# A change to a kernel

A Trainium2 kernel in raw Bass. Each change is traced through the code before it is run; then its result is given, and at the end why.

## The inputs

From the reference program:

~~~python
D_MODEL = 1024
BATCH = 1
SEQ = 256
DEPTH = 2
HEAD_DIM = 64
ROPE_THETA = 10000.0
RET_HEADS = 4
RET_DK = 64
RET_DV = 64
RET_CHUNK = 128
SWA_Q_HEADS = 6
SWA_KV_HEADS = 2
SWA_WINDOW = 128
SWA_BLOCK = 128
MLA_HEADS = 6
MLA_Q_RANK = 384
MLA_KV_RANK = 256
MLA_NOPE = 64
MLA_ROPE = 32
MLA_V = 64
MLA_BLOCK = 128
RET_W = RET_HEADS * RET_DV
SWA_W = SWA_Q_HEADS * HEAD_DIM
MLA_W = MLA_HEADS * MLA_V
D_MIX = RET_W + SWA_W + MLA_W
IN_SIZES = (
    RET_HEADS * RET_DK,
    RET_HEADS * RET_DK,
    RET_W,
    RET_W,
    SWA_Q_HEADS * HEAD_DIM,
    SWA_KV_HEADS * HEAD_DIM,
    SWA_KV_HEADS * HEAD_DIM,
    MLA_Q_RANK,
    MLA_KV_RANK,
    MLA_ROPE,
)
IN_COLS = sum(IN_SIZES)
N_EXPERTS = 16
N_GROUPS = 4
EXPERTS_PER_GROUP = N_EXPERTS // N_GROUPS
TOP_K = 2
D_EXPERT = 256
DEEPNORM_ALPHA = (2 * DEPTH) ** 0.25
DEEPNORM_BETA = (8 * DEPTH) ** -0.25
LN_EPS = 1e-5
RMS_EPS = 1e-6
NEG_INF = -1e30
N_HEADS = 8
N_KV_HEADS = 2
GQA_GROUP = N_HEADS // N_KV_HEADS
def setup_inputs(seed=0):
    out = dict(first_inputs(seed))
    for name, value in second_inputs(seed + 1).items():
        if name != "x":
            out[name + "_2"] = value
    return out
def setup_inputs(seed=0):
    import zlib
    import numpy as np
    out = dict(_drawn_inputs(seed))
    spreads = {}
    factors = {'ret_gn_w': 8.0,
     'swa_sinks': 8.0,
     'mla_q_norm_w': 5.607,
     'mla_kv_norm_w': 5.541,
     'b_gate_2': 8.0,
     'attn_sink_2': 23.925}
    for name, (base, spread) in spreads.items():
        noise = np.random.default_rng([zlib.crc32(name.encode()), seed]).standard_normal(out[name].shape)
        drawn = base * np.exp(spread * noise) if base else spread * noise
        out[name] = __import__('jax').numpy.asarray(drawn.astype(out[name].dtype))
    for name, factor in factors.items():
        out[name] = (out[name] * factor).astype(out[name].dtype)
    return out
~~~

## The kernel

This version passes the check below. Parts that the changes do not touch are left out, as marked.

~~~python
# ... lines 1 to 3 stand in the diff
from contextlib import ExitStack
F32 = mybir.dt.float32
F32R = mybir.dt.float32r
I32 = mybir.dt.int32
ACT = mybir.ActivationFunctionType
ALU = mybir.AluOpType
AX = mybir.AxisListType
P = 128
T = 256
NC = T // P
D = 1024
DK = D // P
DEPTH = 2
ALPHA = (2 * DEPTH) ** 0.25
LN_EPS, RMS_EPS, NEG = 1e-5, 1e-6, -1e30
# ... lines 19 to 29 left out
AQ, AK, AV, PP, GA, GB, IN2 = 0, 512, 640, 768, 1280, 2304, 3328
AH, AG = 8, 2
NU2 = 2816 // FE
# ... lines 33 to 38 stand in the diff
S1_UQ, S1_UKV, S1_RQ, S1_OUT = 6, 8, 10, 14
S1 = S1_OUT + 4
MOE_RING, MOE_FIRST, MOE_OWN = 3 * RING + 5, 2, 2
# ... lines 42 to 112 left out
CONSTANTS, COMMON, PER_BLOCK = _constants()
# ... lines 114 to 137 left out
    def __init__(self, sem, per_layer, first=0):
        self.sem, self.per_layer, self.first = sem, per_layer, first
    def after(self, l, n):
        return l * self.per_layer + (n + self.first)
def program(nc, a, out):
    ctx = ExitStack()
    with ctx:
# ... lines 145 to 154 left out
        op_hi = sb("op_hi", [P, DK, T], F32R)
        op_lo = sb("op_lo", [P, DK, T], F32R)
# ... lines 157 to 160 left out
        const = sb("const", [P, COMMON])
        per_block = sb("per_block", [P, PER_BLOCK])
        table = sb("table", [P, 2, D])
# ... lines 164 to 210 left out
        ident = c("ident")
# ... lines 212 to 258 left out
        ssq, mla_rstd = take(4), take(4)
        negm, rsum = take(16), take(16)
        es, dsink = take(16), take(16)
# ... lines 262 to 267 stand in the diff
        biased = take(32).rearrange("p (c e) -> p c e", c=NC)
        order = take(32).rearrange("p (g n) -> p g n", g=8)
        gscore, ghot = take(8), take(8)
# ... lines 271 to 276 left out
        bank = [ctx.enter_context(nc.psum_tensor(f"bank{i}", [P, 512], F32)) for i in range(8)]
        TPB = 4
# ... lines 279 to 281 left out
        def by_quarter(ch, h, k):
            return bank[(6, 7, 0, 1)[2 * h + k // 2]][:, (k % 2) * P:(k % 2) * P + P]
        def ybank(ch, n):
            return bank[2 * ch + n]
# ... lines 286 to 297 left out
        part_hi, part_lo = signal("part_hi"), signal("part_lo")
        first_ss, first_rstd = signal("first_ss"), signal("first_rstd")
        moe_in = [signal(f"moe_in{i}", 32 * moe_uses(i)) for i in range(0, MOE_RING + MOE_FIRST, 2)]
        F = {}
        for name, n, first in (
# ... lines 303 to 309 left out
            ("mix_c0", 2, 0), ("ln_var", 4, 0), ("ln_rstd", 4, 0), ("ln1", 4, 0), ("table", 64, 0),
            ("sums_out", 4, 0), ("xT_a", 4, 0), ("logit", 8, 0), ("logit_out", 2, 0), ("folded", 2, 0), ("logits", 1, 0), ("routed", 1, 0),
            ("hot", 1, 0), ("counted", 1, 0), ("ranked", 1, 0), ("sized", 1, 0), ("in_slot", 2, 0), ("xs_hi", 4, 0), ("xs_lo0", 2, 0), ("xs_lo", 2, 0),
            ("gathered", 2 * DK, 0), ("xg_a", 4, 0), ("xg_d", 12, 0), ("gates", 1, 0), ("slot", PAIRS, 0), ("of_slot", PAIRS, 0),
# ... lines 314 to 319 stand in the diff
        for name, n, first in (
            ("x_ready", 12, 2), ("cur", 1, 0), ("opT", 16, 0), ("op_hi", 16, 0), ("op_lo", 16, 0),
# ... lines 322 to 336 left out
        def split_hi(act, raw_count, number, slot, first=HALF, second=HALF, parts=(0, 1)):
            for i, (r, h) in enumerate(halves((raw[slot], whi[slot]), first, second)):
# ... lines 339 to 343 left out
                nc.scalar.activation(h, r, ACT.Copy).then_inc(hi_made.sem, 1)
        def split_lo(dve, number, slot, first=HALF, second=HALF, parts=(0, 1), on=nc.vector):
            for i, (r, h, o) in enumerate(halves((raw[slot], whi[slot], wlo[slot]), first, second)):
# ... lines 347 to 349 left out
                on.tensor_tensor(o, r, h.bitcast(F32), ALU.subtract).then_inc(lo_made.sem, 1)
# ... lines 351 to 354 left out
        def moe_done(engine, l, s, layers_ago=0):
            done = F["done_b" if s % 2 else "done_a"]
            engine.wait_ge(done.sem, done.after(l, s // 2 + 1 - layers_ago * (MOE // 2)))
# ... lines 358 to 366 left out
        def _(sp):
            sp.dma_start(ident, a["constants"][:, 0:P]).then_inc(ident_in.sem, 16)
# ... lines 369 to 432 left out
                    sp.wait_ge(F["x_ready"].sem, F["x_ready"].after(l, 0))
                    sp.dma_start(table[:, i, :], a[name][bass.ds(l, 1), :].to_broadcast([P, D])).then_inc(F["table"].sem, 16)
# ... lines 435 to 450 left out
                    sp.wait_ge(F["ln1"].sem, F["ln1"].after(l, 4))
                    sp.dma_start(table[:, i, :], a[name][bass.ds(l, 1), :].to_broadcast([P, D])).then_inc(F["table"].sem, 16)
# ... lines 453 to 487 left out
                sp.wait_ge(G["x_ready"].sem, G["x_ready"].after(l, 0))
# ... lines 489 to 504 left out
            for ch in range(NC):
                for nh, done in enumerate((final_a, final_d) if ch == 0 else (final_d, final_a)):
                    sp.wait_ge(done.sem, ch + 1)
                    cols_of = slice(512 * nh, 512 * nh + 512)
# ... lines 509 to 511 left out
        def _(pool):
# ... lines 513 to 528 left out
                pool.sem_inc(F["x_ready"].sem, 1)
# ... lines 530 to 539 left out
            def rotate(x1, x2, cos, sin, t1, t2):
                tt = nc.gpsimd.tensor_tensor
# ... lines 542 to 555 left out
                pool.wait_ge(F["proj"].sem, F["proj"].after(l, 6))
# ... lines 557 to 576 left out
                pool.wait_ge(F["proj"].sem, F["proj"].after(l, 8))
# ... lines 578 to 597 left out
                    pool.wait_ge(F["ln_var"].sem, F["ln_var"].after(l, n + 1))
                    nc.gpsimd.tensor_tensor(lrstd[:, n % 2:n % 2 + 1], lve[:, n % 2:n % 2 + 1], half[:, 0:1], ALU.pow).then_inc(F["ln_rstd"].sem, 1)
# ... lines 600 to 603 left out
                pool.wait_ge(F["x_ready"].sem, F["x_ready"].after(DEPTH, 2 * ch - 2))
                pool.sem_inc(G["x_ready"].sem, 1)
# ... lines 606 to 612 left out
            for l in range(DEPTH):
# ... lines 614 to 616 left out
                pool.wait_ge(G["proj"].sem, G["proj"].after(l, 4))
# ... lines 618 to 626 left out
                pool.drain()
# ... lines 628 to 633 left out
        def _(pe):
            pe.wait_ge(ident_in.sem, 16)
            def wait(S, name, l, n):
                pe.wait_ge(S[name].sem, S[name].after(l, n))
# ... lines 638 to 644 left out
            def slab(number, slot, n, tiles, dst, opening, closing, c0_signal=None, hi=op_hi, lo=op_lo, before=None, paired=False, first_half=False):
                if not first_half:
                    slab_ready(number)
                for ch in range(NC):
# ... lines 649 to 661 left out
                    if ch == 0 and c0_signal is not None:
                        i.then_inc(c0_signal.sem, 1)
                i.then_inc(slab_done.sem, 1)
            def transposes_c(S, ch, ready, place=lambda ch, h, k: bank[TPB + 2 * ch + h][:, k * P:k * P + P], halves_of=range(2)):
                for h in halves_of:
                    ready(h)
                    for k in range(4):
                        o = (4 * h + k) * P
                        i = nc.tensor.transpose(place(ch, h, k), x[:, ch, o:o + P], ident)
                    i.then_inc(S["opT"].sem, 1)
# ... lines 672 to 677 stand in the diff
                        at = (slot + s) % RING
# ... lines 679 to 689 stand in the diff
                            continue
                        for k in range(4):
                            t = 4 * s + k
                            before(ch, t)
                            tok = slice(ch * P, ch * P + P)
                            w = tile_pair(at, k) if paired else tile(at, 512, 2, k, 0, 512)
                            i = products(dst(ch), op_hi[:, t, tok], op_lo[:, t, tok], *w, t == 0, t == DK - 1)
# ... lines 697 to 730 left out
            def units(S, l, base, per_layer, j0, count, n0, before, parts, between=None, paired=True):
# ... lines 732 to 737 left out
                wait(S, "a", l, 2 * n0 + 1)
                unit_up(num(j0 + 2), (j0 + 2) % RING, S["h_c0"], None, paired,
                        between=lambda: unit_transposes(S, l, 0, n0 + 1))
# ... lines 741 to 753 left out
            class Jobs:
# ... lines 755 to 762 left out
                def done(self, i):
# ... lines 764 to 773 left out
            for l in range(DEPTH):
                jobs = Jobs(F, l, RELEASE1)
                num = lambda j: slab_number(0, S1, l, j)
                def x_transposed(ch, halves_of=range(2)):
                    def ready(h):
                        if l > 0:
                            wait(F, "x_ready", l, 2 * ch + h - 3)
                        elif h == 0:
                            pe.wait_ge(x_in[ch].sem, 16)
                    transposes_c(F, ch, ready, halves_of=halves_of)
                def x_ready(*turns):
                    def before(ch, t):
                        for h, turn in enumerate(turns):
                            if (ch, t) == turn:
                                x_transposed(1, (h,))
                        if t % 4 == 0:
                            wait(F, "op_lo", l, 2 * ch + t // 4 + 1)
                    return before
                def block1(b, j, before=None, halves=range(2), first_half=False):
                    n = BLOCKS1[b][1]
                    at = 2 * (b % 2)
# ... lines 795 to 809 stand in the diff
                nc.tensor.transpose(bank[7][:, 0:n], rows_of[:, :], ident[0:n, 0:n]).then_inc(F["cols"].sem, 1)
                wait(F, "proj", l, 4)
                for t in range(5):
                    o = CQ + t * P
                    for ch in range(NC):
                        i = nc.tensor.transpose(bank[4 + t // 2][:, (t % 2) * T + ch * P:(t % 2) * T + ch * P + P], proj[:, ch, o:o + P], ident)
# ... lines 816 to 946 left out
                        i.then_inc(F["opT"].sem, 1)
# ... lines 948 to 1016 left out
                done = ("done_a", "done_b")
# ... lines 1018 to 1104 left out
                def all_down(p):
                    w = expert_slabs(down_slab(p))
                    wait(F, "aT_out", l, p + 1)
                    for e in range(2):
# ... lines 1109 to 1114 left out
                        i.then_inc(F[done[e]].sem, 1)
# ... lines 1116 to 1139 left out
                def general():
# ... lines 1141 to 1155 left out
                    pe.drain()
# ... lines 1157 to 1164 left out
                nc.switch_bb(f"joined{l}")
                far.append((general, branch))
            for l in range(DEPTH):
# ... lines 1168 to 1173 stand in the diff
                        pe.wait_ge(part_lo.sem, 2 * ch + t // 4 + 1)
                    if t % 4 == 2:
                        wait(G, "op_lo", l, 2 * ch + t // 4 + 1)
                def transposes_h(h, banks, part):
                    for n in (2 * h, 2 * h + 1):
                        for ch in range(NC):
                            if n == 2 * h:
                                wait(G, "x_ready", l, part + ch + 1)
                            for k in range(2):
                                o = (2 * n + k) * P
                                i = nc.tensor.transpose(bank[banks + n][:, k * T + ch * P:k * T + ch * P + P], x[:, ch, o:o + P], ident)
                        i.then_inc(G["opT"].sem, 1)
                def pairs_ready(n0, banks=None, part=None):
                    def before(ch, t):
                        if ch == 0 and t % 2 == 0:
                            wait(G, "op_lo", l, n0 + t // 2 + 1)
                        if banks is not None and ch == 1 and t == 0:
# ... lines 1191 to 1198 stand in the diff
                units(G, l, BASE2, S2, 0, NU2, 0, first_ready, by_half, lambda: transposes_h(0, TPB, 0))
                def block2(b, j, at, before=None):
                    for h in range(2):
                        slab(num(j + h), (j + h) % RING, 512, range(4 * h, 4 * h + 4), lambda ch: bank[at + ch][:, :],
                             h == 0, h == 1, G["q_c0"] if h else None, before=before)
                block2(0, S2_Q, 0, pairs_ready(4, TPB, 2))
# ... lines 1205 to 1280 left out
                        i.then_inc(G["opT"].sem, 1)
# ... lines 1282 to 1313 left out
        def _(act):
            def wait(S, name, l, n):
                act.wait_ge(S[name].sem, S[name].after(l, n))
# ... lines 1317 to 1321 left out
            def units_hi(S, l, base, per_layer, j0, count, n0, col, more=True, second=lambda: None):
# ... lines 1323 to 1327 left out
                def silu(u, last_slab, chunks=range(NC), of=lambda ch: bank[HB + ch]):
                    for ch in chunks:
                        if ch == 0:
                            wait(S, "h_c0", l, u + (n0 + 1))
                        else:
                            act.wait_ge(slab_done.sem, last_slab + 1 + RING)
                        nc.scalar.activation(sg[:, ch, :], of(ch)[:, 0:FE], ACT.Silu,
                                             scale=1.0 if col is None else col(ch)).then_inc(S["sg"].sem, 1)
# ... lines 1336 to 1340 left out
                def hi_part(n, to=act_hi):
                    wait(S, "aT", l, n)
                    nc.scalar.activation(to.rearrange("p f t -> p (f t)"), bank[AB][:, :], ACT.Copy).then_inc(S["a_hi"].sem, 1)
                def unit(u):
                    hi_part(u + n0)
# ... lines 1346 to 1351 left out
                unit(count - 1)
                hi_part(n0 + count, last_hi)
# ... lines 1354 to 1359 stand in the diff
                    nc.scalar.activation(hi[:, 4 * h:4 * h + 4, ch * P:ch * P + P], bank[banks + 2 * ch + h][:, :].rearrange("p (k t) -> p k t", k=4),
                                         ACT.Copy).then_inc(S["op_hi"].sem, 1)
            for l in range(DEPTH):
                def block_out(b, j):
                    c0, n = BLOCKS1[b]
                    at = 2 * (b % 2)
                    for ch in range(NC):
# ... lines 1367 to 1370 left out
                        nc.scalar.activation(proj[:, ch, c0:c0 + n], bank[at + ch][:, 0:n], ACT.Copy).then_inc(F["proj"].sem, 1)
                def copies(dst, n0, count0):
                    for n, (d, rows, width) in enumerate(dst):
                        wait(F, "job", l, n0 + n + 1)
                        nc.scalar.activation(d, bank[4 + (n0 + n) % 4][0:rows, 0:width], ACT.Copy).then_inc(F["copied"].sem, 1)
# ... lines 1376 to 1386 left out
                def mix_hi(n, job, t0, nt, scales=None):
# ... lines 1388 to 1391 left out
                    else:
                        for k in range(nt):
                            i = nc.scalar.activation(op_hi[:, t0 + k, :], b[:, k * T:k * T + T], ACT.Copy, scale=scales[:, k:k + 1])
                    i.then_inc(F["mix_hi"].sem, 1)
                if l == 0:
                    act.wait_ge(slab_done.sem, 1)
                    act.wait_ge(raw_in[0][0].sem, 16)
                    for h, made in enumerate((first_hi, hi_made)):
                        tile_of = slice(512 * h, 512 * h + 512)
                        nc.scalar.activation(whi[0][:, tile_of], raw[0][:, tile_of], ACT.Copy).then_inc(made.sem, 1)
                        operand_hi_c(F, l, h, TPB, ((0, h),))
                    hi1(0, 0, (1,))
# ... lines 1404 to 1410 stand in the diff
                block_out(0, 0)
                hi1(l, 4)
                block_out(1, 2)
                hi1(l, 5)
                for n, (c0, w) in enumerate(((CQ, 384), (CKV, 256))):
                    for ch in range(NC):
                        act.drain()
                        nc.scalar.activation(rot1[:, 0:w], proj[:, ch, c0:c0 + w], ACT.Square, accum_out=ss_raw1[:, 2 * n + ch:2 * n + ch + 1]).then_inc(F["ss_raw"].sem, 1)
                wait(F, "cur", l, 1)
                for n, tiles in enumerate(((0, 1), (2, 3), (4,))):
# ... lines 1421 to 1429 left out
                for h in range(2):
                    act.wait_ge(slab_done.sem, slab_number(0, S1, l, S1_UQ + h) + 1 + RING)
                    for ch in range(NC):
                        nc.scalar.activation(proj[:, ch, MQ + 288 * h:MQ + 288 * h + 288], bank[2 + 4 * h + ch][:, 0:288], ACT.Copy,
                                             scale=mla_rstd[:, ch:ch + 1]).then_inc(F["mla_q"].sem, 1)
                    hi1(l, 9 + h)
                act.wait_ge(slab_done.sem, slab_number(0, S1, l, S1_UKV + 1) + 1 + RING)
                for h in (1, 0):
                    for ch in range(NC):
# ... lines 1439 to 1441 left out
                        for d, s in ((kd, kv[:, :, 0:MN]), (vd, kv[:, :, MN:128])):
                            nc.scalar.activation(d, s, ACT.Copy, scale=mla_rstd[:, 2 + ch:3 + ch]).then_inc(F["mla_kv"].sem, 1)
# ... lines 1444 to 1454 left out
                for n, h in enumerate(MLA_ORDER):
                    wait(F, "job", l, AT1["T_mla"] + n + 1)
                    nc.scalar.activation(mla_t[0:MD, h:h + MH + 1:MH, :], bank[4 + (AT1["T_mla"] + n) % 4][0:MD, :].rearrange("p (n t) -> p n t", n=2),
                                         ACT.Copy).then_inc(F["copied"].sem, 1)
# ... lines 1459 to 1485 left out
                def sums_out(ch, nh):
# ... lines 1487 to 1490 left out
                    nc.scalar.activation(sums_of[:, ch, 512 * nh:512 * nh + 512], ybank(ch, nh)[:, :], ACT.Copy).then_inc(F["sums_out"].sem, 1)
# ... lines 1492 to 1507 left out
                wait(F, "ln1", l, 4)
# ... lines 1509 to 1511 left out
                for k in range(0, DK, 2):
                    wait(F, "gathered", l, k + 1)
                    nc.scalar.activation(by_expert(xg[:, 0, k, :]), in_bank(gather_bank(k)[:, :]), ACT.Copy).then_inc(F["xg_a"].sem, 1)
# ... lines 1515 to 1521 left out
                def down_hi(p, nh):
# ... lines 1523 to 1528 left out
                    nc.scalar.activation(pair_y[p][0][:, 512 * nh:512 * nh + 512], bank[6 + nh][:, :], ACT.Copy, scale=slot_gates[:, p:p + 1]).then_inc(F["y_hi"].sem, 1)
                with act.If(size > SEATS):
                    for n in range(4):
                        wait(F, "turned", l, n + 1)
                        ch, h = n // 2, n % 2
                        nc.scalar.activation(xT2[:, 4 * h:4 * h + 4, ch * P:ch * P + P], bank[4 + n][:, :].rearrange("p (k t) -> p k t", k=4),
                                             ACT.Copy).then_inc(F["xT2"].sem, 1)
# ... lines 1536 to 1545 left out
                with act.Else():
                    act.sem_inc(F["xT2"].sem, 4)
                    for p in range(PAIRS):
# ... lines 1549 to 1553 left out
                        for n in range(2 * NC):
                            r, o = slice(SEATS * n, SEATS * n + SEATS), P + 2 * p + n % 2
                            nc.scalar.activation(slot_gates[r, p:p + 1], bank[5][r, o:o + 1], ACT.Copy)
                        nc.scalar.activation(of_slot[p], bank[5][:, 0:P], ACT.Copy).then_inc(F["of_slot"].sem, 1)
                        for nh in range(2) if p else ():
                            down_hi(p - 1, nh)
# ... lines 1560 to 1565 stand in the diff
                        act.drain()
                        if stage == 0:
                            wait(G, "x_ready", l, 0)
                        nc.scalar.activation(proj[:, ch, GA:GA + D], x[:, ch, :], ACT.Square, accum_out=ss_raw2[:, ch:ch + 1]).then_inc(G["ss_raw"].sem, 1)
                def operand_hi_k(stage, banks=TPB):
                    for n in range(4):
                        wait(G, "opT", l, (0, 4, 12)[stage] + n + 1)
                        for k in range(2):
                            t = 2 * n + k
                            i = nc.scalar.activation(op_hi[:, t, :], bank[banks + n][:, k * T:k * T + T], ACT.Copy,
                                                     scale=cur2[:, 8 * stage + t:8 * stage + t + 1])
                        i.then_inc(G["op_hi"].sem, 1)
                def column(ch):
                    return rms2[:, ch:ch + 1]
# ... lines 1580 to 1593 stand in the diff
                            moe_done(act, DEPTH, last_use(WHI_SLOT[2]), 1)
                            hi2(l, 2)
                    act.wait_ge(first_rstd.sem, 1)
# ... lines 1597 to 1607 left out
                def block_out(b, j, c0, n, at):
                    for ch in range(NC):
# ... lines 1610 to 1613 left out
                        nc.scalar.activation(proj[:, ch, c0:c0 + n], bank[at + ch][:, 0:n], ACT.Copy, scale=column(ch)).then_inc(G["proj"].sem, 1)
                def copies(dst, n0):
                    for n, (d, width) in enumerate(dst):
                        wait(G, "job", l, n0 + n + 1)
                        nc.scalar.activation(d, bank[4 + (n0 + n) % 4][:, 0:width], ACT.Copy).then_inc(G["copied"].sem, 1)
# ... lines 1619 to 1682 left out
            def square(part, ch, o, n, to):
                act.wait_ge(G["x_ready"].sem, G["x_ready"].after(DEPTH - 1, 8 + part))
                act.drain()
                nc.scalar.activation(proj[:, ch, GA + o:GA + o + n], x[:, ch, o:o + n], ACT.Square, accum_out=ss_raw2[:, to:to + 1]).then_inc(G["ss_raw"].sem, 1)
# ... lines 1687 to 1689 left out
            for ch, nh in ((0, 0), (1, 1)):
# ... lines 1691 to 1693 left out
                nc.scalar.activation(v, v, ACT.Copy, scale=rms2[:, ch:ch + 1]).then_inc(final_a.sem, 1)
        @block.vector
        def _(dve):
            tt, ts, stt = nc.vector.tensor_tensor, nc.vector.tensor_scalar, nc.vector.scalar_tensor_tensor
            def wait(S, name, l, n):
                dve.wait_ge(S[name].sem, S[name].after(l, n))
# ... lines 1700 to 1705 left out
            def units_lo(S, l, base, per_layer, j0, count, n0, col):
                def ahead(j_fixed, u, parts=(0, 1)):
                    split_lo(dve, l * per_layer + u * 3 + (base + j_fixed), j_fixed % RING, parts=parts)
                def activations(u, chunks=range(NC), of=lambda ch: bank[HB + ch]):
                    for ch in chunks:
                        wait(S, "sg", l, u * 2 + (2 * n0 + ch + 1))
                        stt(out=av[:, ch, :], in0=of(ch)[:, FE:2 * FE], scalar=col(u, ch), in1=sg[:, ch, :],
                            op0=ALU.mult, op1=ALU.mult).then_inc(S["a"].sem, 1)
                def lo_part(n, to=act_lo, hi=act_hi):
                    wait(S, "a_hi", l, n)
                    tt(to.rearrange("p f t -> p (f t)"), bank[AB][:, :],
                       hi.rearrange("p f t -> p (f t)").bitcast(F32), ALU.subtract).then_inc(S["a_lo"].sem, 1)
# ... lines 1718 to 1731 left out
                lo_part(n0 + count, last_lo, last_hi)
                return lambda j_fixed: ahead(j_fixed, count - 1)
            def operand_lo_c(S, l, n0, banks, order=((0, 0), (0, 1), (1, 0), (1, 1)), hi=op_hi, lo=op_lo):
                for n, (ch, h) in enumerate(order):
                    wait(S, "op_hi", l, n0 + n + 1)
# ... lines 1737 to 1746 stand in the diff
                        i = stt(out=op_lo[:, t, tok], in0=by_quarter(ch, h, k), scalar=cur2[:, t:t + 1],
# ... lines 1748 to 1754 stand in the diff
                at = 0
                for _, n in vectors:
                    i = nc.vector.tensor_copy(cur[:, at:at + n], cols[:, bass.ds(l * n + row, n)])
                    at, row = at + n, row + DEPTH * n
                return i
            for l in range(DEPTH):
                if l == 0:
                    for h, (made, lo) in enumerate(((first_hi, first_lo), (hi_made, lo_made))):
                        dve.wait_ge(made.sem, 1)
                        tile_of = slice(512 * h, 512 * h + 512)
                        tt(wlo[0][:, tile_of], raw[0][:, tile_of], whi[0][:, tile_of].bitcast(F32), ALU.subtract).then_inc(lo.sem, 1)
# ... lines 1766 to 1774 left out
                dve.drain()
# ... lines 1776 to 1779 left out
                if l == 0:
# ... lines 1781 to 1786 left out
                    dve.drain()
# ... lines 1788 to 1794 left out
                ts(ssq[:, 2:4], ss_raw1[:, 2:4], 1.0 / 256, RMS_EPS, ALU.mult, ALU.add).then_inc(F["ssq"].sem, 1)
# ... lines 1796 to 1865 left out
                for h in range(RH):
                    n = AT1["s_ret"] + h
                    wait(F, "job", l, n + 1)
                    tt(ret_w[:, h, :], bank[4 + n % 4][:, 0:384], decay[:, h, :], ALU.mult).then_inc(F["weighted"].sem, 1)
# ... lines 1870 to 1877 left out
                dve.drain()
                ts(gn[:, 0:8], gn[:, 0:8], 1.0 / HD, None, ALU.mult)
                dve.drain()
                tt(heads(rot1), o, by_head(0), ALU.subtract).then_inc(F["ret_out"].sem, 1)
                dve.drain()
                tt(rot2, rot1, rot1, ALU.mult)
                dve.drain()
                nc.vector.tensor_reduce(gn[:, 8:16], heads(rot2), axis=AX.X, op=ALU.add)
                dve.drain()
                ts(gn[:, 8:16], gn[:, 8:16], 1.0 / HD, LN_EPS, ALU.mult, ALU.add).then_inc(F["ret_var"].sem, 1)
                wait(F, "silu_g", l, 1)
                tt(ret_c, ret_c, proj[:, :, RG:RG + 256], ALU.mult)
                dve.drain()
                wait(F, "ret_rstd", l, 1)
                tt(heads(rot1), heads(rot1), by_head(16), ALU.mult).then_inc(F["ro"].sem, 1)
                mix_lo(2, AT1["o_mla"], 5, 2)
                mix_lo(3, AT1["o_mla"] + 1, 7, 1)
                mix_lo(4, AT1["T_ro"], 0, 2, True)
# ... lines 1896 to 1926 stand in the diff
                        stt(out=rw_g[n], in0=bank[4][:, NE * n:NE * n + NE].unsqueeze(1).to_broadcast([P, DK, NE]), scalar=-1.0 / D, in1=rw_g[n],
                            op0=ALU.mult, op1=ALU.add)
                    nc.vector.tensor_copy(tails, bank[4][:, DEPTH * NE:2 * DEPTH * NE]).then_inc(rw_centred.sem, 1)
                def second_pass(nh):
                    v = x[:, 1, 512 * nh:512 * nh + 512]
                    stt(out=v, in0=v, scalar=lrstd[:, 1:2], in1=table[:, 1, 512 * nh:512 * nh + 512], op0=ALU.mult, op1=ALU.add).then_inc(F["ln1"].sem, 1)
                def logits():
                    wait(F, "folded", l, 2)
                    for ch in range(NC):
                        i = stt(out=biased[:, ch, :], in0=bank[5][:, NE * ch:NE * ch + NE], scalar=lrstd[:, ch:ch + 1],
# ... lines 1937 to 1943 stand in the diff
                    v = x[:, ch, 512 * h:512 * h + 512].rearrange("p (q j) -> p j q", j=4)
                    tt(lo, v, hi.bitcast(F32), ALU.subtract).then_inc(F["xs_lo"].sem, 1)
                wait(F, "routed", l, 1)
                def step(i):
                    dve.drain()
                def ranks(v, groups, diff, beats, out):
                    n = [P, groups, 4, 4]
                    least = c("beat4").rearrange("p (i j) -> p i j", i=4).unsqueeze(1).to_broadcast(n)
                    step(tt(diff, v.unsqueeze(2).to_broadcast(n), v.unsqueeze(3).to_broadcast(n), ALU.subtract))
# ... lines 1953 to 1971 left out
                dve.drain()
# ... lines 1973 to 1985 left out
                tt(gates, gates, grec.unsqueeze(2).to_broadcast([P, NC, 16]), ALU.mult).then_inc(F["gates"].sem, 1)
                slots(1)
                dve.drain()
# ... lines 1989 to 1995 left out
                def down_lo(p, nh):
                    wait(F, "y_hi", l, 2 * p + nh + 1)
                    hi, lo = (y[:, 512 * nh:512 * nh + 512] for y in pair_y[p])
                    stt(out=lo, in0=bank[6 + nh][:, :], scalar=slot_gates[:, p:p + 1], in1=hi.bitcast(F32), op0=ALU.mult, op1=ALU.subtract).then_inc(F["y_lo"].sem, 1)
# ... lines 2000 to 2019 left out
                with dve.Else():
# ... lines 2021 to 2033 left out
                        if p < 3:
                            late_out(2 * p + 2)
# ... lines 2036 to 2047 stand in the diff
                   -1.0, None, ALU.mult)
                def operand_lo_k(stage, banks=TPB, tiles=range(4)):
                    for n in tiles:
                        wait(G, "op_hi", l, (0, 4, 12)[stage] + n + 1)
                        for k in range(2):
                            t = 2 * n + k
                            i = stt(out=op_lo[:, t, :], in0=bank[banks + n][:, k * T:k * T + T], scalar=cur2[:, 8 * stage + t:8 * stage + t + 1],
                                    in1=op_hi[:, t, :].bitcast(F32), op0=ALU.mult, op1=ALU.subtract)
                        i.then_inc(G["op_lo"].sem, 1)
                def mean_squares(stage):
                    wait(G, "ss_raw", l, 2 * stage + 2)
                    ts(ss2, ss_raw2[:, 0:2], 1.0 / D, RMS_EPS, ALU.mult, ALU.add).then_inc(G["ss"].sem, 1)
                def ffn_residual(run, last_slab, order, parts):
                    for m in parts:
# ... lines 2062 to 2067 left out
                        stt(out=v, in0=ybank(ch, nh)[:, :], scalar=0.5, in1=v, op0=ALU.mult, op1=ALU.add).then_inc(G["x_ready"].sem, 1)
# ... lines 2069 to 2204 left out
                    tt(v, bank[4 + 2 * ch + nh][:, :], v, ALU.add).then_inc(G["x_ready"].sem, 1)
# ... lines 2206 to 2221 left out
            def scaled(ch, nh):
                cols_of = slice(512 * nh, 512 * nh + 512)
# ... lines 2224 to 2263 left out
~~~

## The check

Each version is built for the chip and then run in the instruction-level simulator with its race detector on. The run must end, and the outputs must be finite and agree with the reference within bounds. A version can fail by a data race, a semaphore race, a deadlock, NaN or inf, wrong values, a read of memory that it has not written, or a refusal by the build. The simulator fills memory that was never written with NaN and refuses most reads of bytes that still belong to an earlier tile.

## Change 1, to the kernel above

~~~diff
--- before.py
+++ after.py
@@ -1,3 +1,4 @@
+import math
 import numpy as np
 import concourse.bass as bass
 from concourse import mybir
@@ -33,6 +34,8 @@
 POOLS = (2, 4, 8, 16)
 GATES = (GB, GB + 512, GA, GA + 512)
 RING = 3
+ROOT = math.isqrt(D)
+assert ROOT * ROOT == D
 SLAB = 2048
 HALF = SLAB // 2
 BLOCKS1 = [(SV, 512), (CKV, 288), (SQ, 512), (RQ, 512), (RV, 512)]
@@ -262,6 +265,7 @@
         gn = take(8 * 3)
         stats = take(24).rearrange("p (c n) -> p c n", c=NC)
         mv = take(4).rearrange("p (c n) -> p c n", c=NC)
+        chunk_sums, chunk_shift, chunk_squares = stats[:, 1, 0:2], stats[:, 1, 2:3], stats[:, 1, 3:5]
         lve = take(2)
         lrstd = take(2)
         scores = take(32).rearrange("p (c e) -> p c e", c=NC)
@@ -314,6 +318,7 @@
             ("sg", PAIRS, 0), ("a", PAIRS, 0), ("aT", PAIRS, 0), ("aT_out", PAIRS, 0),
             ("done_a", MOE // 2, MOE // 2), ("done_b", MOE // 2, MOE // 2), ("y0_a", PAIRS, 0), ("y0_b", PAIRS, 0),
             ("y_hi", 2 * PAIRS, 0), ("y_lo", 2 * PAIRS, 0), ("y", 4, 0), ("turned", 4, 0), ("xT2", 4, 0),
+            ("x_part", 1, 0), ("opT_part", 1, 0), ("op_hi_part", 1, 0), ("ln_mean", 1, 0), ("ln_square", 2, 0),
         ):
             F[name] = signal("f_" + name, n, first)
         G = {}
@@ -672,6 +677,16 @@
             def kept_busy(times, n, src, b=TPB):
                 for _ in range(times):
                     nc.tensor.matmul(bank[b][:, 0:n], ident, src, start=True, stop=True)
+            def turned_by_quarters(S, l, place):
+                kept_busy(5, 512, const[:, 0:512], 7 if l < DEPTH - 1 else 5)
+                for quarter in range(2):
+                    if quarter == 0:
+                        wait(F, "x_part", l, 1)
+                    else:
+                        wait(F, "x_ready", l + 1, -3)
+                    for k in (2 * quarter, 2 * quarter + 1):
+                        i = nc.tensor.transpose(place(0, 0, k), x[:, 0, k * P:k * P + P], ident)
+                    i.then_inc((F["opT_part"] if quarter == 0 else S["opT"]).sem, 1)
             def slabs_by_chunk(number, slot, dst, c0_signal, before, paired, hi_ready=None):
                 for ch in range(NC):
                     for s in range(2):
@@ -679,11 +694,13 @@
                         if ch == 0:
                             slab_ready(number + s)
                         if hi_ready is not None and ch == s == 0:
-                            hi_ready()
                             for k in range(4):
+                                if k % 2 == 0:
+                                    hi_ready(k // 2)
                                 wh, wl = tile(at, 512, 2, k, 0, 512)
                                 nc.tensor.matmul(dst(0), op_hi[:, k, 0:P], wh, start=k == 0, stop=False)
                                 nc.tensor.matmul(dst(0), op_hi[:, k, 0:P], wl, start=False, stop=False)
+                            hi_ready(2)
                             before(0, 0)
                             for k in range(4):
                                 i = nc.tensor.matmul(dst(0), op_lo[:, k, 0:P], tile(at, 512, 2, k, 0, 512)[0], start=False, stop=False)
@@ -795,15 +812,22 @@
                     for h in halves:
                         slab(num(j + h), (j + h) % RING, n, range(4 * h, 4 * h + 4), lambda ch: bank[at + ch][:, 0:n],
                              h == 0, h == 1, F["blk_c0"] if h else None, before=before, first_half=first_half and h == 0)
+                def first_hi_ready(piece):
+                    if piece == 0:
+                        wait(F, "op_hi_part", l - 1, 1)
+                    elif piece == 1:
+                        wait(F, "op_hi", l, 1)
+                    else:
+                        x_transposed(0, (1,))
                 if l == 0:
                     kept_busy(5, P, ident)
-                x_transposed(0)
-                if l == 0:
+                    x_transposed(0)
                     kept_busy(7, P, ident, 3)
                     block1(0, 0, x_ready((0, 2), (0, 2)), first_half=True)
                 else:
+                    turned_by_quarters(F, l - 1, lambda ch, h, k: bank[TPB][:, k * P:k * P + P])
                     slabs_by_chunk(num(0), 0, lambda ch: bank[ch][:, :], F["blk_c0"], x_ready((0, DK - 2), (0, DK - 1)), False,
-                                   lambda: wait(F, "op_hi", l, 1))
+                                   first_hi_ready)
                 block1(1, 2)
                 pe.wait_ge(cols_in.sem, 16 * (len(VECTORS1) + len(VECTORS2) + len(NORM1)))
                 n = COLS + 2 * DK * DEPTH
@@ -1168,6 +1192,8 @@
                 jobs = Jobs(G, l, RELEASE2)
                 num = lambda j: slab_number(BASE2, S2, l, j)
                 def normed_ready(ch, t):
+                    if (ch, t) == (0, 2):
+                        transposes_c(G, 0, lambda h: wait(F, "x_ready", DEPTH, h - 3), by_quarter, (1,))
                     if (ch, t) in ((0, DK - 1), (1, 0)):
                         transposes_c(G, 1, lambda h: wait(F, "x_ready", DEPTH, h - 1), by_quarter, (ch,))
                     if t % 4 == 0:
@@ -1191,8 +1217,8 @@
                             transposes_h(1, banks, part)
                     return before
                 if l == 0:
-                    transposes_c(G, 0, lambda h: wait(F, "x_ready", DEPTH, h - 3), by_quarter)
-                    kept_busy(2, P, ident, 5)
+                    turned_by_quarters(G, DEPTH - 1, by_quarter)
+                    kept_busy(4, P, ident, 5)
                     first_ready = normed_ready
                 else:
                     first_ready = pairs_ready(0, TPB, -2)
@@ -1354,6 +1380,18 @@
                 if more:
                     ahead(j0 + 3, count - 1)
                     ahead(j0 + 4, count - 1)
+            unread = lambda nh: proj[:, 1, GA + 512 * nh:GA + 512 * nh + 512]
+            def chunk_mean(l):
+                for nh in range(2):
+                    wait(F, "y", l, 2 * nh + 2)
+                    nc.scalar.activation(unread(nh), ybank(1, nh)[:, :], ACT.Copy, scale=-1.0 / (ROOT * D), accum_out=chunk_sums[:, nh:nh + 1])
+                act.drain()
+                nc.scalar.activation(chunk_shift, chunk_sums[:, 0:1], ACT.Identity, bias=chunk_sums[:, 1:2])
+                act.drain()
+                nc.scalar.activation(mv[:, 1, 0:1], chunk_shift, ACT.Copy, scale=-1.0 * ROOT).then_inc(F["ln_mean"].sem, 1)
+            def chunk_square(l, nh):
+                nc.scalar.activation(unread(nh), ybank(1, nh)[:, :], ACT.Square, scale=1.0 / ROOT, bias=chunk_shift,
+                                     accum_out=chunk_squares[:, nh:nh + 1]).then_inc(F["ln_square"].sem, 1)
             def operand_hi_c(S, l, n0, banks, order=((0, 0), (0, 1), (1, 0), (1, 1)), hi=op_hi):
                 for n, (ch, h) in enumerate(order):
                     wait(S, "opT", l, n0 + n + 1)
@@ -1404,7 +1442,13 @@
                     operand_hi_c(F, l, 2, TPB, ((1, 0), (1, 1)))
                     hi1(0, 1)
                 else:
-                    operand_hi_c(F, l, 0, TPB)
+                    wait(F, "opT_part", l - 1, 1)
+                    by_tile = bank[TPB][:, :].rearrange("p (k t) -> p k t", k=4)
+                    nc.scalar.activation(op_hi[:, 0:2, 0:P], by_tile[:, 0:2, :], ACT.Copy).then_inc(F["op_hi_part"].sem, 1)
+                    wait(F, "opT", l, 1)
+                    nc.scalar.activation(op_hi[:, 2:4, 0:P], by_tile[:, 2:4, :], ACT.Copy).then_inc(F["op_hi"].sem, 1)
+                    chunk_square(l - 1, 1)
+                    operand_hi_c(F, l, 1, TPB, ((0, 1), (1, 0), (1, 1)))
                 moe_done(act, l, last_use(WHI_SLOT[2]), 1)
                 hi1(l, 2)
                 hi1(l, 3)
@@ -1560,6 +1604,8 @@
                     for nh in range(2):
                         following(1, (nh,))
                         down_hi(PAIRS - 1, nh)
+                chunk_mean(l)
+                chunk_square(l, 0)
             for l in range(DEPTH):
                 def squares(stage):
                     for ch in range(NC):
@@ -1580,14 +1626,21 @@
                 wait(G, "cur", l, 1)
                 if l == 0:
                     for n in range(4):
-                        wait(G, "opT", l, n + 1)
+                        if n:
+                            wait(G, "opT", l, n + 1)
+                        else:
+                            wait(F, "opT_part", DEPTH - 1, 1)
                         ch, h = n // 2, n % 2
                         for k in range(4):
+                            if n == 0 and k == 2:
+                                wait(G, "opT", l, 1)
                             t = 4 * h + k
                             i = nc.scalar.activation(op_hi[:, t, ch * P:ch * P + P], by_quarter(ch, h, k), ACT.Copy, scale=cur2[:, t:t + 1])
                             if k == 1:
                                 i.then_inc(part_hi.sem, 1)
                         i.then_inc(G["op_hi"].sem, 1)
+                        if n == 0:
+                            chunk_square(DEPTH - 1, 1)
                         if h == 1:
                             nc.scalar.activation(proj[:, ch, GA:GA + D], x[:, ch, :], ACT.Square, accum_out=ss_raw2[:, ch:ch + 1]).then_inc(G["ss_raw"].sem, 1)
                         if n == 1:
@@ -1737,10 +1790,11 @@
                     part = (slice(None), slice(4 * h, 4 * h + 4), slice(ch * P, ch * P + P))
                     tt(lo[part], bank[banks + 2 * ch + h][:, :].rearrange("p (k t) -> p k t", k=4), hi[part].bitcast(F32),
                        ALU.subtract).then_inc(S["op_lo"].sem, 1)
-            def scaled_lo(ch, halves_of=range(2)):
+            def scaled_lo(ch, halves_of=range(2), tiles=range(4)):
                 for h in halves_of:
-                    dve.wait_ge(part_hi.sem, 2 * ch + h + 1)
-                    for k in range(4):
+                    if 0 in tiles:
+                        dve.wait_ge(part_hi.sem, 2 * ch + h + 1)
+                    for k in tiles:
                         if k == 2:
                             dve.wait_ge(G["op_hi"].sem, G["op_hi"].after(0, 2 * ch + h + 1))
                         t, tok = 4 * h + k, slice(ch * P, ch * P + P)
@@ -1748,7 +1802,8 @@
                                 in1=op_hi[:, t, tok].bitcast(F32), op0=ALU.mult, op1=ALU.subtract)
                         if k == 1:
                             i.then_inc(part_lo.sem, 1)
-                    i.then_inc(G["op_lo"].sem, 1)
+                    if 3 in tiles:
+                        i.then_inc(G["op_lo"].sem, 1)
             def row_max(dst, src):
                 nc.vector.tensor_reduce(dst, src, axis=AX.X, op=ALU.max, negate=True)
             def layer_columns(l, vectors, cur, row):
@@ -1896,31 +1951,32 @@
                 lo1(l, 15)
                 lo1(l, 16)
                 lo1(l, 17)
-                def layer_norm(n0, there, done, between=None, last=None):
-                    wait(F, "table", l, 16 * (n0 + 2))
+                def layer_norm(there, done, last):
+                    wait(F, "table", l, 32)
                     for ch in range(NC):
                         for nh in range(2):
                             there(ch, nh)
                             nc.vector.bn_stats(stats[:, ch, 6 * nh:6 * nh + 6], ybank(ch, nh)[:, :])
-                            if ch and between is not None:
-                                between(nh)
                         dve.drain()
                         nc.vector.bn_aggr(mv[:, ch, :], stats[:, ch, :])
                         dve.drain()
                         ts(lve[:, ch:ch + 1], mv[:, ch, 1:2], LN_EPS, None, ALU.add).then_inc(F["ln_var"].sem, 1)
                         for nh in range(2):
-                            cols_of = slice(512 * nh, 512 * nh + 512)
-                            stt(out=x[:, ch, cols_of], in0=ybank(ch, nh)[:, :], scalar=mv[:, ch, 0:1], in1=table[:, 0, cols_of],
-                                op0=ALU.subtract, op1=ALU.mult)
+                            first_norm_pass(ch, nh)
                         dve.drain()
-                        wait(F, "ln_rstd", l, n0 + ch + 1)
-                        if ch and last is not None:
+                        wait(F, "ln_rstd", l, ch + 1)
+                        if ch:
                             last()
                             break
                         for nh in range(2):
-                            v, cols_of = x[:, ch, 512 * nh:512 * nh + 512], slice(512 * nh, 512 * nh + 512)
-                            stt(out=v, in0=v, scalar=lrstd[:, ch:ch + 1], in1=table[:, 1, cols_of],
-                                op0=ALU.mult, op1=ALU.add).then_inc(F[done].sem, 1)
+                            last_norm_pass(ch, 512 * nh).then_inc(F[done].sem, 1)
+                def first_norm_pass(ch, nh):
+                    cols_of = slice(512 * nh, 512 * nh + 512)
+                    stt(out=x[:, ch, cols_of], in0=ybank(ch, nh)[:, :], scalar=mv[:, ch, 0:1], in1=table[:, 0, cols_of],
+                        op0=ALU.subtract, op1=ALU.mult)
+                def last_norm_pass(ch, o, n=512):
+                    v = x[:, ch, o:o + n]
+                    return stt(out=v, in0=v, scalar=lrstd[:, ch:ch + 1], in1=table[:, 1, o:o + n], op0=ALU.mult, op1=ALU.add)
                 if l == 0:
                     dve.wait_ge(rw_total.sem, 1)
                     for n in range(DEPTH):
@@ -1937,7 +1993,7 @@
                                 in1=tails[:, NE * l:NE * l + NE], op0=ALU.mult, op1=ALU.add)
                     i.then_inc(F["logits"].sem, 1)
                     second_pass(0)
-                layer_norm(0, lambda ch, nh: wait(F, "sums_out", l, 2 * ch + nh + 1), "ln1", last=logits)
+                layer_norm(lambda ch, nh: wait(F, "sums_out", l, 2 * ch + nh + 1), "ln1", logits)
                 def token_lo(ch, h):
                     wait(F, "xs_hi", l, 2 * ch + h + 1)
                     lo, hi = (t[:, ch, 4 * h:4 * h + 4, :] for t in (xs_lo, xs_hi))
@@ -2036,12 +2092,41 @@
                     following(1, (0,))
                     for nh in range(2):
                         down_lo(PAIRS - 1, nh)
-                def next_lo(h):
-                    if l < DEPTH - 1:
-                        operand_lo_c(F, l + 1, h, TPB, ((0, h),))
-                    else:
-                        scaled_lo(0, (h,))
-                layer_norm(2, lambda ch, nh: wait(F, "y", l, 2 * nh + ch + 1), "x_ready", next_lo)
+                wait(F, "table", l, 64)
+                for nh in range(2):
+                    wait(F, "y", l, 2 * nh + 1)
+                    nc.vector.bn_stats(stats[:, 0, 6 * nh:6 * nh + 6], ybank(0, nh)[:, :])
+                dve.drain()
+                nc.vector.bn_aggr(mv[:, 0, :], stats[:, 0, :])
+                dve.drain()
+                ts(lve[:, 0:1], mv[:, 0, 1:2], LN_EPS, None, ALU.add).then_inc(F["ln_var"].sem, 1)
+                first_norm_pass(0, 0)
+                dve.drain()
+                wait(F, "ln_rstd", l, 3)
+                last_norm_pass(0, 0, 256).then_inc(F["x_part"].sem, 1)
+                last_norm_pass(0, 256, 256).then_inc(F["x_ready"].sem, 1)
+                first_norm_pass(0, 1)
+                dve.drain()
+                if l < DEPTH - 1:
+                    last_norm_pass(0, 512).then_inc(F["x_ready"].sem, 1)
+                    operand_lo_c(F, l + 1, 0, TPB, ((0, 0),))
+                else:
+                    scaled_lo(0, (0,), (0, 1))
+                    last_norm_pass(0, 512).then_inc(F["x_ready"].sem, 1)
+                    scaled_lo(0, (0,), (2, 3))
+                wait(F, "ln_mean", l, 1)
+                first_norm_pass(1, 0)
+                wait(F, "ln_square", l, 2)
+                stt(out=lve[:, 1:2], in0=chunk_squares[:, 0:1], scalar=LN_EPS, in1=chunk_squares[:, 1:2], op0=ALU.add, op1=ALU.add).then_inc(F["ln_var"].sem, 1)
+                first_norm_pass(1, 1)
+                if l < DEPTH - 1:
+                    operand_lo_c(F, l + 1, 1, TPB, ((0, 1),))
+                else:
+                    scaled_lo(0, (1,))
+                dve.drain()
+                wait(F, "ln_rstd", l, 4)
+                for nh in range(2):
+                    last_norm_pass(1, 512 * nh).then_inc(F["x_ready"].sem, 1)
                 dve.wait_ge(lo_made.sem, 2 * RING + 2 * slab_number(0, S1, l + 1, 2))
             for l in range(DEPTH):
                 ts(nsink[:, 0:16].rearrange("p (c h) -> p c h", c=NC), sinks2[:, bass.ds(l, 1), :].to_broadcast([P, NC, AH]),
~~~

### Trace

Step 1. Hunks in order.
- `ROOT = math.isqrt(D)` = 32, asserted.
- `chunk_sums`, `chunk_shift`, `chunk_squares` alias `stats[:, 1, 0:5]`.
- New F signals: `x_part`, `opT_part`, `op_hi_part`, `ln_mean` (1 per layer), `ln_square` (2).
- PE: `turned_by_quarters` fills a spare bank (7 or 5), then transposes tiles 0,1 and tiles 2,3 separately. `hi_ready` takes a piece number.
- PE, F: `first_hi_ready`; the l > 0 opening transposes into `bank[TPB]`, bank 4.
- PE, G: half 1 of chunk 0 is transposed at (0, 2); the opening uses `by_quarter`.
- ACT: `chunk_mean`, `chunk_square` on banks 2 and 3, scratch `proj[:, 1, 1280:2304]`; the operand copy of chunk 0 is split in both the F and G openings.
- DVE: `scaled_lo` gains `tiles`; `layer_norm` keeps only the first norm; the second is written out with chunk 1's statistics from ACT.

Step 2. Arithmetic of the new statistics. `scale=-1.0 / (ROOT * D)` sums to -mean/32 over both halves; `chunk_shift` adds the two; `scale=-1.0 * ROOT` gives +mean in `mv[:, 1, 0:1]`. Square of y/32 - mean/32, summed over 1024 columns, is sum((y-mean)^2)/1024, the variance. The `stt` adds both halves and LN_EPS. Values are right.

Step 3. Are the small ACT results read too soon on the same engine? `act.drain()` stands after the two accumulations and again after the Identity. `chunk_square` reads `chunk_shift` behind the second drain. DVE reads `mv` behind `wait(F, "ln_mean", l, 1)` and the squares behind `ln_square` 2. Earlier users of `stats[:, 1]` are the first norm's DVE instructions, whose results lead through `ln_rstd` and the routing to `y`, which ACT awaits. These bytes are ordered.

Step 4. Counts. The DVE now increments `x_ready` on `last_norm_pass(0, 256, 256)`, `last_norm_pass(0, 512)` and the two chunk 1 passes: four, as before, so offsets -3, -2, -1, 0 name chunk 0 half 0, chunk 0 half 1, then chunk 1. `ln_var` still rises by four, and Pool's n = 3 uses column 1, which the `stt` writes. `y` waits 2 and 4 for chunk 1 match the old `2 * nh + ch + 1`. Nothing is off here.

Step 5. Banks 2 and 3, ACT against DVE: can `first_norm_pass(1, 0)` read bank 2 while `chunk_square(l, 0)` reads it? `ln_mean` alone does not stop that, since the increment precedes the square. But DVE first runs `operand_lo_c(F, l + 1, 0, ...)`, which waits `op_hi` 1, and ACT issues that copy after `chunk_square(l, 0)`; the Trainium skill's PSUM page calls the ScalarE queue strict FIFO. In the last layer `scaled_lo` waits for `part_hi` and `op_hi` in the same way. `first_norm_pass(1, 1)` on bank 3 follows `ln_square` 2. While `chunk_square(l, 1)` reads bank 3, DVE is on bank 2. This placement holds.

Step 6. PE writes over banks 0 to 3 in the next F layer. Bank 0 gets its first product after `op_hi_part`, hence after `x_part`, hence after `first_norm_pass(0, 0)`. Bank 1 comes after chunk 1's transposes, which wait for `x_ready` -1 and 0. `block1(1, 2)` uses banks 2 and 3 later still. Closed.

Step 7. The last layer's opening through `by_quarter`: k = 0,1 go to bank 6 and k = 2,3 to bank 7. ACT copies tiles 0,1 from bank 6 after `opT_part` while PE may already be writing bank 7. These are different banks. DVE takes bank 6 after `part_hi`, with ACT on bank 7. Half 1 lands in banks 0 and 1 after `x_ready` -2, by which time DVE has read them. `HB`'s value is left out.

Step 8. The F opening for l = 1. The call is `turned_by_quarters(F, l - 1, lambda ch, h, k: bank[TPB][:, k * P:k * P + P])`, so all four tiles go to bank 4. Run by hand:
- DVE: `last_norm_pass(0, 0, 256)` raises `x_part`; next, at once, `last_norm_pass(0, 256, 256)` raises `x_ready` to -3.
- PE: waits `x_part`, transposes k = 0 and 1 into bank 4 columns 0:256, raises `opT_part`; then `wait(F, "x_ready", l + 1, -3)`, and transposes k = 2 and 3 into bank 4 columns 256:512.
- ACT: `wait(F, "opT_part", l - 1, 1)`, then copies `by_tile[:, 0:2, :]`, bank 4 columns 0:256, raising `op_hi_part`.

Does anything hold PE's k = 2 transpose until ACT's copy is over? The only wait between is `x_ready`, which DVE raises with no wait on ACT. `op_hi_part` is awaited by PE only in `first_hi_ready(0)`, after both quarters. Nothing holds ACT's copy back until quarter 1 ends either: its wait is `opT_part`, and `wait(F, "opT", l, 1)` comes after the copy. So a TensorE write and a ScalarE read of one bank, all quadrants, are unordered. The columns are disjoint, yet the PSUM page states that any two engines on one bank and quadrant collide, at disjoint columns too, and that the guard must be by bank rather than address.

Step 9. Do they actually overlap in time? `x_ready` follows `x_part` by one 256-column DVE pass, a few hundred nanoseconds by the VectorE rates, while PE does two transposes; ACT's copy starts as `opT_part` lands and lasts some hundreds of nanoseconds by the ScalarE rates. PE then has `x_ready` in hand or nearly so, and its transposes fall inside the copy. Overlap is the ordinary case, and no edge excludes it.

Step 10. Remaining places. `kept_busy(5, 512, const[:, 0:512], ...)` now runs before any wait on the norm; bank 7 was last read by `down_lo` and `down_hi`, whose outputs the `y` products consume, though those PE lines are left out. Deadlock: PE at (0, 2) needs `x_ready` -2, raised after `scaled_lo(0, (0,), (0, 1))`, which needs `part_hi` 1 from `opT_part`, from `x_part`; the chain has no cycle. In F, `x_ready` -2 is raised before DVE waits on `op_hi`, so that ends too. Scratch `proj[:, 1, GA:GA + D]` is later rewritten only behind ACT in the printed lines.

Step 11. Weighing. Values, counts and progress hold. The one fault found is bank 4 at the start of layer 1: PE's second-quarter transposes against ACT's first-quarter copy, with no edge between them. The last layer's form avoids it through two banks; this one does not. The forecast is a PSUM bank conflict, with the doubt that the detector might compare bytes only.

Verdict before the run: it fails with a data race (chance of passing: 27 in 100).

### Result

The version failed with a data race.

~~~text
PsumBankConflict: PSUM bank conflict (core 0): Activation READ(bank4) and the earlier PE WRITE(bank4) both use PSUM bank 4, partitions 0-31, and nothing orders them: the earlier instruction is PE instruction #1070 and engine Activation is only synchronized with PE instructions through #1068.
Prior Instruction I-2492 :  PE Matmult out=[dt.float32@bank4_set+384:[[512, 128], [1, 128]]] in=[dt.float32@sb_const_set:[[1312, 128], [1, 128]], dt.float32@sb_x_set+384:[[2048, 128], [1, 128]]] start_tensor_calc=True stop_tensor_calc=True is_transpose=True tile_size=(128, 128) tile_position=(0, 0)  update:S[f_opT]++1
Current Instruction I-8431 : ACT Activation wait:S[f_opT_part]>=1 out=[dt.float32r@sb_op_hi_set:[[2048, 128], [256, 2], [1, 128]]] in=[dt.float32@bank4_set:[[512, 128], [1, 256]], 0, 1, 0] func=ActivationFunctionType.Copy  update:S[f_op_hi_part]++1
~~~

## Trying a fix

Step 8 found this fault. PE #1070 at `bank4_set+384` is the k = 3 transpose, in columns 384:512; Activation reads columns 0:256 behind only `f_opT_part`, which covers PE through #1068. The repair makes the F opening's second quarter wait for `op_hi_part`.

~~~diff
--- before.py
+++ after.py
@@ -685,4 +685,6 @@
                     else:
                         wait(F, "x_ready", l + 1, -3)
+                        if S is F:
+                            wait(F, "op_hi_part", l, 1)
                     for k in (2 * quarter, 2 * quarter + 1):
                         i = nc.tensor.transpose(place(0, 0, k), x[:, 0, k * P:k * P + P], ident)
~~~

ACT's first copy needs only `opT_part`, so the new wait closes no cycle, and it orders the bank 4 read before both later transposes. `op_hi_part` reaches 1 for layer 0, the count that `first_hi_ready(0)` already awaits. The last layer calls with G and is untouched, its quarters being in banks 6 and 7. The remaining risk is a second conflict or a scratch overlap that this stop hid, perhaps through `HB` or another left-out line. Chance of passing: 82 in 100.

The patched version passed the check.

The pass confirms that the added wait closes the bank 4 conflict and that no other fault stopped the run; the patched version was not run on a chip. The patch cures the fault: the read and the later writes are in one bank and the same quadrants, so they must be ordered, and putting the read first keeps ACT's early start. It gives up the overlap of PE's second-quarter transposes with ACT's first copy, but keeps the split copies and the early products. The doubt about `HB` was a guess at left-out lines.

## Why change 1 failed

The rule that decides this stands on the Trainium skill's PSUM page: two engines on one bank and quadrant must be ordered, even at disjoint columns. The page records `PSUM_COLLISION` and mostly wrong data for the reader, so a run on the chip goes wrong when the accesses overlap. Before the change, `operand_hi_c` waited for `opT`, raised after the fourth transpose, so ACT's read followed every PE write there.

The trace in hindsight. Step 8 decided it: it named the bank, both sides of the pair and the missing edge. Step 9's "Overlap is the ordinary case" is a timing guess that the run does not show; the message calls the PE write the earlier instruction and objects to the missing order. Step 10 looked only at bank 7 for `kept_busy` and leaned on left-out PE lines; the last layer fills bank 5. The result settles the closing doubt: this checker goes by bank and partitions and does not compare bytes only. The patched version's pass supports steps 2 to 7 in the simulator only.

To carry over. When one signal over a PSUM bank is split so that a reader starts on the first part, check that the producer's later writes go to another bank or another quadrant, or are ordered against that reader by a wait on one side; disjoint columns do not order two engines.
